# A change to a kernel

A Trainium2 kernel in raw Bass for eight cores. Each change is traced through the code before it is run; then its result is given, and at the end why.

## The inputs

From the reference program:

~~~python
D_MODEL = 2048
BATCH = 32
SEQ = 256
DEPTH = 2
DEC_BATCH = 4
DEC_SEQ = 1024
PAST_LEN = 256
GRID_W = 64
N_BRANCH = 4
BRANCH_W = D_MODEL // 2
QK_NOPE = 128
QK_ROPE = 64
V_HEAD = 128
N_HEADS = BRANCH_W // V_HEAD
Q_LORA = 512
KV_LORA = 256
ROPE_BASE = 10000.0
Q_BLOCK = 128
SHORT_K = 3
POOL_WINDOWS = (2, 4, 8, 16)
POOL_GROUPS = 4
POOL_GW = BRANCH_W // POOL_GROUPS
CONF_K = 31
EPS = 1e-6
SEG_SIZES = (Q_LORA, KV_LORA + QK_ROPE, BRANCH_W,
             BRANCH_W, BRANCH_W, BRANCH_W, BRANCH_W,
             BRANCH_W, BRANCH_W,
             2 * BRANCH_W, BRANCH_W,
             N_BRANCH * D_MODEL)
IN_COLS = Q_LORA + KV_LORA + QK_ROPE + 10 * BRANCH_W + N_BRANCH * D_MODEL
kernel_name = "hybrid_mla_conv_pool_conformer_diffusion_step"
def setup_inputs(seed: int = 0) -> dict:
    key = jax.random.key(seed)
    ks = jax.random.split(key, 26)
    f32 = jnp.float32
    nrm = lambda k, shape, s: jax.random.normal(k, shape, f32) * s
    D, W = D_MODEL, BRANCH_W
    return {
        'x_prompt': nrm(ks[0], (BATCH, SEQ, D), 1.0),
        'x_sample': nrm(ks[1], (DEC_BATCH, DEC_SEQ, D), 1.0),
        'cache_kv': nrm(ks[2], (DEC_BATCH, DEPTH, PAST_LEN, KV_LORA + QK_ROPE), 1.0),
        'c': nrm(ks[3], (DEC_BATCH, D), 1.0),
        'c_ctx': nrm(ks[4], (D,), 1.0),
        'w_ada': nrm(ks[5], (DEPTH, D, 3 * D), 0.5 * D ** -0.5),
        'b_ada': nrm(ks[6], (DEPTH, 3 * D), 0.02),
        'norm_w': 1.0 + nrm(ks[7], (DEPTH, D), 0.05),
        'w_in': nrm(ks[8], (DEPTH, D, IN_COLS), D ** -0.5),
        'q_norm_w': 1.0 + nrm(ks[9], (DEPTH, Q_LORA), 0.05),
        'w_qb': nrm(ks[10], (DEPTH, Q_LORA, N_HEADS * (QK_NOPE + QK_ROPE)), Q_LORA ** -0.5),
        'kv_norm_w': 1.0 + nrm(ks[11], (DEPTH, KV_LORA), 0.05),
        'w_kvb': nrm(ks[12], (DEPTH, KV_LORA, N_HEADS * (QK_NOPE + V_HEAD)), KV_LORA ** -0.5),
        'conv3_w': nrm(ks[13], (DEPTH, SHORT_K, W), SHORT_K ** -0.5),
        'conv3_b': nrm(ks[14], (DEPTH, W), 0.02),
        'pool_w': nrm(ks[15], (DEPTH, POOL_GROUPS, POOL_GW, POOL_GW), POOL_GW ** -0.5),
        'pool_scale': 1.0 + nrm(ks[16], (DEPTH, W), 0.05),
        'dw_w': nrm(ks[17], (DEPTH, CONF_K, W), CONF_K ** -0.5),
        'dw_b': nrm(ks[18], (DEPTH, W), 0.02),
        'cln_w': 1.0 + nrm(ks[19], (DEPTH, W), 0.05),
        'cln_b': nrm(ks[20], (DEPTH, W), 0.02),
        'w_bproj': nrm(ks[21], (DEPTH, N_BRANCH, W, D), W ** -0.5),
        'w_out': nrm(ks[22], (DEPTH, D, D), D ** -0.5),
        'final_norm_w': 1.0 + nrm(ks[23], (D,), 0.05),
    }
~~~

## The kernel

This version passes the check below. Parts that the changes do not touch are left out, as marked.

~~~python
import contextlib
import numpy as np
import concourse.bass as bass
import concourse.mybir as mybir
from concourse.bass_utils import run_bass_kernel_spmd
F32, BF16 = mybir.dt.float32, mybir.dt.bfloat16
AF = mybir.ActivationFunctionType
ALU = mybir.AluOpType
AX = mybir.AxisListType
D = 2048
W = 1024
T = 1024
# ... lines 13 to 55 left out
class Queue:
    def __init__(self, eng, sems):
        self.eng, self.sems = eng, sems
        self.cnt = [0] * len(sems)
        self.ev = [None] * len(sems)
# ... lines 61 to 73 left out
class Ctx:
    def __init__(self, nc, es):
# ... lines 76 to 79 left out
        self.dve = Eng(nc.vector, sem("s_dve"))
        self.pool = Eng(nc.gpsimd, sem("s_pool"))
        self.sp = Eng(nc.sync, sem("s_sp"))
        self.qs = Queue(self.sp, [sem(f"qs{i}") for i in range(16)])
        self.qg = Queue(self.pool, [sem(f"qg{i}") for i in range(16)])
        self.alt = 0
    def _deps(self, eng, reads, writes):
        need = {}
        def add(ev):
# ... lines 89 to 92 left out
        for t in reads:
            for ev in t.w.values():
                add(ev)
            if t.excl:
                for ev in t.r.values():
                    if ev.sem is not eng.sem:
                        add(ev)
        for t in writes:
            for ev in t.w.values():
                add(ev)
            for ev in t.r.values():
                add(ev)
        for ev in need.values():
            eng.wait(ev)
    def _commit(self, ev, reads, writes):
        k = id(ev.sem)
        for t in reads:
            t.r[k] = ev
        for t in writes:
            t.w = {k: ev}
            t.r = {}
    def op(self, eng, reads, writes, emit):
        reads, writes = _tl(reads), _tl(writes)
        self._deps(eng, reads, writes)
        ins = emit()
# ... lines 118 to 124 stand in the diff
            writes = writes + out.t
            oap = out.ap
        if isinstance(in_, View):
            reads = reads + in_.t
            iap = in_.ap
        self._deps(q.eng, reads, writes)
        s = q.n % len(q.sems)
# ... lines 132 to 138 stand in the diff
        k = id(ev.sem)
        for t in reads:
            t.r[k] = ev
        for t in writes:
            t.w[k] = ev
            t.r = {}
    def dmas(self, q, pairs):
        reads = _tl([i for _, i in pairs])
        writes = _tl([o for o, _ in pairs])
        self._deps(q.eng, reads, writes)
        evs = []
        for o, i in pairs:
            s = q.n % len(q.sems)
            if q.ev[s] is not None:
                q.eng.wait(q.ev[s])
            q.cnt[s] += 16
            q.eng.h.dma_start(out=o.ap, in_=i.ap).then_inc(q.sems[s], 16)
            ev = Ev(q.sems[s], q.cnt[s])
# ... lines 157 to 159 left out
        for t in writes:
# ... lines 161 to 166 left out
    def mm(self, out, pairs, extra=None):
        reads = [p[0] for p in pairs] + [p[1] for p in pairs]
        n = len(pairs)
        def emit():
            ins = None
            for i, (l, r) in enumerate(pairs):
                ins = self.nc.tensor.matmul(out.ap, lhsT=l.ap, rhs=r.ap, start=(i == 0), stop=(i == n - 1))
            return ins
        self.op(self.pe, reads, [out], emit)
    def tr(self, out, in_, ident):
        self.op(self.pe, [in_, ident], [out], lambda: self.nc.tensor.transpose(out.ap, in_.ap, ident.ap))
    def trs(self, outs_ins, ident):
        def emit():
            ins = None
            for o, i in outs_ins:
                ins = self.nc.tensor.transpose(o.ap, i.ap, ident.ap)
            return ins
        self.op(self.pe, [i for _, i in outs_ins] + [ident], [o for o, _ in outs_ins], emit)
    def actf(self, out, in_, func, bias=None, scale=1.0, accum=None):
        reads = [in_]
        kw = {}
        if isinstance(bias, View):
            reads.append(bias)
            kw["bias"] = bias.ap
        elif bias is not None:
            kw["bias"] = bias
        if isinstance(scale, View):
            reads.append(scale)
            kw["scale"] = scale.ap
        else:
            kw["scale"] = scale
        writes = [out]
        if accum is not None:
            writes.append(accum)
            kw["accum_out"] = accum.ap
        self.op(self.act, reads, writes, lambda: self.nc.scalar.activation(out=out.ap, in_=in_.ap, func=func, **kw))
    def tt(self, out, a, b, op, eng=None):
        eng = eng or self.dve
        self.op(eng, [a, b], [out], lambda: eng.h.tensor_tensor(out=out.ap, in0=a.ap, in1=b.ap, op=op))
    def ts(self, out, a, s1, s2, op0, op1=None, eng=None):
        eng = eng or self.dve
        reads = [a]
# ... lines 209 to 218 left out
    def stt(self, out, a, s, b, op0, op1):
        reads = [a, b]
        sv = s
        if isinstance(s, View):
            reads.append(s)
            sv = s.ap
        self.op(self.dve, reads, [out], lambda: self.nc.vector.scalar_tensor_tensor(out=out.ap, in0=a.ap, scalar=sv, in1=b.ap, op0=op0, op1=op1))
    def copy(self, out, in_, scale=None):
        self.alt ^= 1
        if self.alt:
            self.actf(out, in_, AF.Copy, scale=(1.0 if scale is None else scale))
        elif scale is None:
            self.op(self.dve, [in_], [out], lambda: self.nc.vector.tensor_copy(out=out.ap, in_=in_.ap))
        else:
            self.ts(out, in_, scale, None, ALU.mult)
# ... lines 234 to 241 left out
        self.t = es.enter_context(nc.sbuf_tensor("arena", [128, self.ng * self.G], F32))
        self.gr = [TObj() for _ in range(self.ng)]
        self.free = [True] * self.ng
# ... lines 245 to 249 left out
    def alloc(self, nbytes, soft=False, weight=False, low=False):
        n = -(-nbytes // (self.G * 4))
        if n % 4 == 0 and (n > 4 or low):
            starts = range(0, self.ng - n + 1, 16 if n % 16 == 0 else 8 if n % 8 == 0 else 4)
        else:
            starts = range(self.ng - n, -1, -1)
        for g0 in starts:
            if all(self.free[g0:g0 + n]):
                for j in range(g0, g0 + n):
                    self.free[j] = False
                self.peak = max(self.peak, self.ng - sum(self.free))
                b = Buf(self, g0, n)
                b.weight = weight
                self.ws.note(n * self.G * 4, weight)
                return b
        if soft:
            return None
        raise RuntimeError(f"arena full: want {nbytes}, free {self.nfree()}")
# ... lines 268 to 275 left out
    def free(self):
        self.a.release(self)
    def v(self, dt, w0, w1, pattern=None, parts=128, p0=0, **kw):
        G = self.a.G
        base = self.g0 * G
        if dt == BF16:
            ap = self.a.t[p0:p0 + parts, base:base + self.n * G].bitcast(BF16)[:, w0:w1]
            f0, f1 = w0 // 2, (w1 + 1) // 2
        else:
            ap = self.a.t[p0:p0 + parts, base + w0:base + w1]
            f0, f1 = w0, w1
        if pattern:
            ap = ap.rearrange(pattern, **kw)
        ts = self.a.gr[self.g0 + f0 // G: self.g0 + (f1 - 1) // G + 1]
        return View(ap, ts)
class Chunked:
    def __init__(self, arena, dt, nch, n):
        self.dt, self.nch, self.n = dt, nch, n
        self.b = arena.alloc(nch * n * (2 if dt == BF16 else 4))
    def ch(self, c, t0=0, t1=None, parts=128, pattern=None, p0=0, **kw):
        t1 = self.n if t1 is None else t1
        return self.b.v(self.dt, c * self.n + t0, c * self.n + t1, pattern=pattern, parts=parts, p0=p0, **kw)
    def all(self, c0=0, c1=None, parts=128, p0=0):
        c1 = self.nch if c1 is None else c1
        return self.b.v(self.dt, c0 * self.n, c1 * self.n, pattern="p (c n) -> p c n", parts=parts, p0=p0, c=c1 - c0)
    def free(self):
        self.b.free()
class Chunks:
    def __init__(self, arena, dt, nch, n):
        self.arena, self.dt, self.nch, self.n = arena, dt, nch, n
        self.b = [None] * nch
    def ch(self, c, t0=0, t1=None, parts=128, p0=0, **kw):
        if self.b[c] is None:
            self.b[c] = self.arena.alloc(self.n * (2 if self.dt == BF16 else 4), low=True)
        t1 = self.n if t1 is None else t1
        return self.b[c].v(self.dt, t0, t1, parts=parts, p0=p0, **kw)
    def drop(self, c):
        if self.b[c] is not None:
            self.b[c].free()
            self.b[c] = None
    def free(self):
        for c in range(self.nch):
            self.drop(c)
class Fill:
# ... lines 320 to 328 left out
    def run(self, ns):
        self.owed += ns
        while self.owed > 0:
            cost = self.step()
            if cost is None:
                self.owed = 0.0
                return
            self.owed -= cost
# ... lines 337 to 339 left out
class Psum:
# ... lines 341 to 347 left out
    def alloc(self):
        b0 = self.ring[self.pos % len(self.ring)]
        self.pos = (self.pos + 1) % len(self.ring)
        return PB(self, b0, 1)
    def use(self, ring):
        self.ring, self.pos = list(ring), 0
class PB:
    def __init__(self, ps, b0, nb):
        self.ps, self.b0, self.nb = ps, b0, nb
    def v(self, n0=0, n1=512, parts=128, p0=0, dt=F32, pattern=None, **kw):
        base = self.b0 * 512
        if dt == BF16:
            ap = self.ps.t[p0:p0 + parts, base:base + self.nb * 512].bitcast(BF16)[:, n0:n1]
        else:
            ap = self.ps.t[p0:p0 + parts, base + n0:base + n1]
        if pattern:
            ap = ap.rearrange(pattern, **kw)
        return View(ap, self.ps.banks[self.b0:self.b0 + self.nb])
# ... lines 366 to 369 left out
    def v(self, *idx):
        ap = self.t[idx] if idx else self.t[:]
        return View(ap, [self.o])
# ... lines 373 to 395 left out
    def __init__(self, cx, arena, spec_of, plan=None):
        self.cx, self.arena, self.spec_of = cx, arena, spec_of
# ... lines 398 to 402 left out
        arena.ws = self
# ... lines 404 to 440 left out
def sub(v, ap):
    return View(ap, v.t)
class StopBuild(Exception):
    pass
def build_program(dbg=None, stop=None, plan=None):
    nc = bass.Bass("TRN2", target_bir_lowering=False)
    di = lambda n, s: nc.dram_tensor(n, s, F32, kind="ExternalInput").ap()
    do = lambda n, s: nc.dram_tensor(n, s, F32, kind="ExternalOutput").ap()
    TG = (1024, 512)
    xin = [di("x0", [TG[0], D]), di("x1", [TG[1], D])]
    cache = di("cache", [2, 256, 320])
    condT = di("condT", [128, 32])
# ... lines 453 to 460 stand in the diff
    w_out = di("w_out", [2, 4, 128, 16 * 512])
    pvec = di("pvec", [2, 128, NPV])
    dwt = di("dwt", [2, 128, 64 * 40])
    fnw = di("fnw", [1, D])
    consts = di("consts", [128, 512])
    rope = di("rope", [4, 64, T])
    invcs = [di("invc0", [4, TG[0]]), di("invc1", [4, TG[1]])]
    kmask = di("kmask", [4, 1280])
    flag = di("flag", [128, 1])
    selrow_h = di("selrow_h", [2, 256])
    qsel = di("qsel", [4, 1024])
    youts = [do("y0", [TG[0], D]), do("y1", [TG[1], D])]
    kv_os = [do("kv_o0", [4, 2, 256, 320]), do("kv_o1", [2, 2, 256, 320])]
    scr = [[nc.dram_tensor(f"scr{l}_{g}", [TG[g], D], F32, kind="Internal").ap() for g in range(2)] for l in range(2)]
    dbg_out = {}
    with contextlib.ExitStack() as es:
        cx = Ctx(nc, es)
        ps = Psum(nc, es)
        st = Stats(nc, es)
        cst = Small(nc, es, "cst", [128, 512], F32)
        identb = Small(nc, es, "identb", [128, 128], BF16)
# ... lines 482 to 494 left out
        arena = Arena(nc, es, (nfree - 2048) // 4)
        def spec_of(key):
            kind, l = key[0], key[1]
            flat = lambda ap, k: ap.rearrange("p (k n) -> p k n", k=k)
            if kind == "ada":
                return flat(w_ada[l, key[2]][:, key[3] * 2048:(key[3] + 1) * 2048], 4), 4, 512
# ... lines 501 to 513 stand in the diff
                return flat(pool_w[l], 8), 8, 256
            if kind == "bp":
                j, i = key[3], key[4]
                return flat(w_bproj[l, i * 16 + j], 8), 8, 128
            if kind == "wout":
                h_ = key[4]
                return flat(w_out[l, key[3]][:, h_ * 2048:(h_ + 1) * 2048], 4), 4, 512
# ... lines 521 to 523 left out
        ones = sub(cst.v(), cst.t[:, 128:256])
        ident2 = sub(cst.v(), cst.t[0:2, 0:2])
        cx.dma(cx.qs, cst.v(), consts)
        for l in range(2):
            cx.dma(cx.qs, pvs[l].v(), pvec[l])
        cx.dma(cx.qs, cond_f.v(), condT)
        cx.memset(epsT.v(), EPS)
        cx.memset(epsQ.v(), EPS * 192.0)
        for l in range(2):
            cx.ts(halves[l].v(), sub(pvs[l].v(), pvs[l].t[:, PV["pscale"]:PV["pscale"] + 8]), 0.5, None, ALU.mult)
        cx.dma(cx.qs, flagT.v(), flag)
# ... lines 535 to 547 left out
        def run_ada(l):
# ... lines 549 to 562 left out
            def columns(nb, br):
                brv = br.v(F32, 0, 512, parts=2)
                pt = ps.alloc()
# ... lines 566 to 570 left out
            for nb in range(12):
# ... lines 572 to 574 left out
                wq = [ws.next(("ada", l, nb, q_), look=8) for q_ in range(4)]
# ... lines 576 to 598 left out
        MM = 215.0
# ... lines 600 to 605 left out
        def modulate(l, g, k, out, in_, on_act):
            cnd = g
            amod, shiftT = amods[l], shiftTs[l]
            a_ = sub(amod.v(), amod.t[:, cnd * 16 + k:cnd * 16 + k + 1])
# ... lines 610 to 614 left out
        def start_N(ada):
            T, NT = TG[0], TG[0] // 128
            hT = Chunks(arena, BF16, 16, T)
# ... lines 618 to 624 left out
            for tt in range(NT):
# ... lines 626 to 629 left out
                for kq in range(4):
# ... lines 631 to 633 left out
                    dv = xT.all(kq * 4, kq * 4 + 4)
# ... lines 635 to 643 left out
        def phaseN(l, g, xsrc, xsrc_t):
            T = TG[g]
            NT = T // 128
            NB, NX = 2, 2 if (l, g) == (1, 1) else 4
            hT = Chunks(arena, BF16, 16, T)
# ... lines 649 to 686 left out
        def run_group(l, g, hT, xsrc, xsrc_t, ydst, ydst_t, kvdst, tick, pre_o, tick_o):
            GEN = (g == 0)
            T = TG[g]
            NH, NT = T // 512, T // 128
# ... lines 691 to 693 left out
            KOFF = 256 if GEN else 0
# ... lines 695 to 700 left out
            SL = lambda th: (th * 512, th * 512 + 512)
            def proj(wv, M, th):
                pb = ps.alloc()
                cx.mm(pb.v(0, 512, parts=M),
                      [(sub(wv, wv.ap[:, k, 0:M]), hT.ch(k, th * 512, th * 512 + 512)) for k in range(16)])
                return pb
# ... lines 707 to 715 left out
            def halo(buf):
                if not GEN:
                    return
                v = buf.v(F32, 0, nseq * WP, pattern="p (s l) -> p s l", s=nseq)
                cx.ts(sub(v, v.ap[:, 0:nseq - 1, PAD + L:PAD + L + PAD]), sub(v, v.ap[:, 1:nseq, PAD:PAD + PAD]), flagT.v(), None, ALU.mult)
                cx.ts(sub(v, v.ap[:, 1:nseq, 0:PAD]), sub(v, v.ap[:, 0:nseq - 1, L:L + PAD]), flagT.v(), None, ALU.mult)
# ... lines 722 to 725 left out
            def low(name, c, dst):
                wb, wv = ws.next(("win", l, g, name, c))
                for th in range(NH):
                    pb = proj(wv, 128, th)
                    cx.copy(dst.ch(c, *SL(th)), pb.v())
                wb.free()
            qa = Chunks(arena, F32, 4, T)
            ckv = Chunks(arena, F32, 2, T)
            kpf = Chunked(arena, F32, 1, T)
# ... lines 735 to 768 stand in the diff
                def rms(src, nch, scale, eps, apply):
                    for th in range(NH):
                        sqs = []
                        for c in range(nch):
# ... lines 773 to 781 stand in the diff
                        for sq in sqs:
                            sq.free()
                        yield
                        cx.recip(rv, rv)
                        for c in range(nch):
# ... lines 787 to 789 left out
                def ap_q(c, th, rv):
                    cx.stt(qn.ch(c, *SL(th)), qa.ch(c, *SL(th)), pcol("qnw", c), rv, ALU.mult, ALU.mult)
                ckn = Chunks(arena, F32, 2, T)
                def ap_kv(c, th, rv):
                    cx.stt(ckn.ch(c, *SL(th)), ckv.ch(c, *SL(th)), pcol("kvnw", c), rv, ALU.mult, ALU.mult)
                    cx.actf(ckb.ch(c, KOFF + th * 512, KOFF + th * 512 + 512), ckn.ch(c, *SL(th)), AF.Copy)
                yield from rms(qa, 4, 192.0 / 512, epsQ, ap_q)
                qa.free()
                yield from rms(ckv, 2, 1.0 / 256, epsT, ap_kv)
                ckv.free()
                for th in range(NH):
                    dst = kpT.ch(0, KOFF + th * 512, KOFF + th * 512 + 512, parts=64)
                    kf = kpf.ch(0, *SL(th), parts=64)
# ... lines 803 to 818 stand in the diff
                        cx.memset(sub(cvs[i], cvs[i].ap[:, 320:384]), 0.0)
                        cx.dma(cx.qs, sub(cvs[i], cvs[i].ap[:, 0:320]), cache[l, i * 128:(i + 1) * 128, :])
                    yield
                    for i in range(2):
                        pb = ps.alloc()
                        cx.trs([(pb.v(j * 128, j * 128 + 128), sub(cvs[i], cvs[i].ap[:, j * 128:j * 128 + 128])) for j in range(3)], ident)
                        for j in range(2):
                            cx.copy(ckb.ch(j, i * 128, i * 128 + 128), pb.v(j * 128, j * 128 + 128))
                        cx.copy(kpT.ch(0, i * 128, i * 128 + 128, parts=64), pb.v(256, 384, parts=64))
                        cbs[i].free()
                    yield
                for tt in range(NT):
                    pb = ps.alloc()
                    cx.trs([(pb.v(0, 128), ckn.ch(0, tt * 128, tt * 128 + 128)),
                            (pb.v(128, 256), ckn.ch(1, tt * 128, tt * 128 + 128))], ident)
                    cx.tr(pb.v(256, 320), kpf.ch(0, tt * 128, tt * 128 + 128, parts=64), sub(ident, ident.ap[0:64, 0:64]))
                    ob = arena.alloc(320 * 4)
                    cx.copy(ob.v(F32, 0, 320), pb.v(0, 320))
                    s_, r_ = tt // 2, (tt % 2) * 128
                    cx.dma(cx.qs, kvdst[s_, l, r_:r_ + 128, :], ob.v(F32, 0, 320), writes=[kv_t])
                    ob.free()
                    if tt % 2 == 1:
                        yield
                ckn.free()
                kpf.free()
# ... lines 844 to 850 stand in the diff
            ups = [arena.alloc(8 * NM * 2) for _ in range(2)]
            for b_ in ups:
                cx.memset(b_.v(BF16, 0, 8 * NM), 0.0)
            upps = [arena.alloc(8 * NM * 2) for _ in range(2)]
            vpp = arena.alloc(8 * NX * 4)
# ... lines 856 to 858 left out
            cx.dma(cx.qs, tabs[0].v(F32, 0, 320), dwt[l][:, 0:320])
            def phv(buf):
                return buf.v(BF16, 0, 8 * NM, pattern="p (h s m) -> p h s m", h=8, s=nseq)
# ... lines 862 to 865 left out
            def d_stage1(c):
# ... lines 867 to 869 left out
                if c < 7:
                    cx.dma(cx.qs, tabs[(c + 1) % 2].v(F32, 0, 320), dwt[l][:, (c + 1) * 320:(c + 2) * 320])
                wb, wv = ws.next(("win", l, g, "glub", c))
# ... lines 873 to 878 left out
                wb, wv = ws.next(("win", l, g, "glua", c))
# ... lines 880 to 901 left out
                wb, wv = ws.next(("win", l, g, "gd", c))
                for th in range(NH):
                    pb = proj(wv, 128, th)
                    cx.actf(yD.ch(c, *SL(th)), pb.v(), AF.Silu)
                wb.free()
                next(side_gen, None)
            def d_stage2(c):
                wt, upp = wts[c % 2], upps[c % 2]
                BB = 512 // NX
                for b0 in range(0, 8, BB):
                    acc = ps.alloc()
                    for b in range(b0, b0 + BB):
                        uv = upp.v(BF16, b * NM, b * NM + NM, pattern="p (s m) -> p s m", s=nseq)
                        cx.mm(acc.v((b - b0) * NX, (b - b0 + 1) * NX, pattern="p (s m) -> p s m", s=nseq),
                              [(wt.v(BF16, (b * 5 + d) * 128, (b * 5 + d + 1) * 128), sub(uv, uv.ap[:, :, d:d + 32])) for d in range(5)])
                    bias = sub(pv.v(), pv.t[:, PV["dwb"] + c * 8 + b0:PV["dwb"] + c * 8 + b0 + BB].unsqueeze(2).broadcast_to([128, BB, NX]))
                    cx.tt(vpp.v(F32, b0 * NX, (b0 + BB) * NX, pattern="p (b x) -> p b x", b=BB),
                          acc.v(pattern="p (b x) -> p b x", b=BB), bias, ALU.add)
                vs, vt_ = v_scr[g][c % 2]
                cx.dma(cx.qs, vs.rearrange("(b p x) -> p b x", b=8, p=128), vpp.v(F32, 0, 8 * NX, pattern="p (b x) -> p b x", b=8), writes=[vt_])
                cx.dma(cx.qs, vv.ch(c), vs.rearrange("(c x) -> c x", c=128), reads=[vt_])
            def half(view, th):
                return sub(view, view.ap.rearrange("p (h x) -> p h x", h=8)[:, :, th * 64:th * 64 + 64])
# ... lines 925 to 931 stand in the diff
                    d_stage1(c + 1)
                d_stage2(c)
                if c > 0:
                    d_sq(c - 1)
            d_sq(7)
            for u_ in ups + upps + wts + tabs + [vpp]:
                u_.free()
            for _ in side_gen:
                pass
            def ln():
# ... lines 942 to 959 stand in the diff
                for c in range(8):
                    for th, (_, _, mean, rstd) in enumerate(state):
                        t1 = arena.alloc(2048)
                        tv1 = t1.v(F32, 0, 512)
                        cx.tt(h8(tv1), half(vv.ch(c), th), h8(mean), ALU.subtract)
                        cx.tt(tv1, tv1, rstd, ALU.mult)
                        cx.actf(tv1, tv1, AF.Silu, bias=pcol("clnb", c), scale=pcol("clnw", c))
                        yd = sub(yD.ch(c), yD.ch(c, *SL(th)).ap.rearrange("p (x h) -> p x h", h=8))
                        cx.tt(yd, sub(tv1, tv1.ap.rearrange("p (h x) -> p x h", h=8)), yd, ALU.mult)
                        t1.free()
                        yield
                    vv.drop(c)
# ... lines 972 to 975 left out
            yA = Chunks(arena, BF16, 8, T)
            yB = Chunks(arena, BF16, 8, T)
            yC = Chunks(arena, BF16, 8, T)
            def gen_ga():
                for c in range(8):
                    wb, wv = ws.next(("win", l, g, "ga", c))
# ... lines 982 to 997 left out
            def gen_b():
# ... lines 999 to 1001 left out
                def front(c):
                    cxp = cxps[c % 2]
                    cgs = [arena.alloc(2048) for _ in range(NH)]
                    wb, wv = ws.next(("win", l, g, "cg", c))
# ... lines 1006 to 1011 left out
                    wb, wv = ws.next(("win", l, g, "xc", c))
# ... lines 1013 to 1025 left out
                def back(c):
                    wb, wv = ws.next(("win", l, g, "bg", c))
# ... lines 1028 to 1034 left out
                    wb, wv = ws.next(("win", l, g, "gb", c))
# ... lines 1036 to 1053 left out
            def gen_c():
# ... lines 1055 to 1060 left out
                def xp(c):
                    wb, wv = ws.next(("win", l, g, "xp", c))
# ... lines 1063 to 1068 left out
                def gc(c):
                    wb, wv = ws.next(("win", l, g, "gc", c))
# ... lines 1071 to 1078 left out
                def stage2(c, icb):
# ... lines 1080 to 1083 left out
                    cur, oth, half = bufB, bufC, 1
# ... lines 1085 to 1107 left out
                for gi in range(4):
                    yield from xp(gi * 2)
                    if gi > 0:
                        flush()
                        stage3(gi - 1)
                        yield 4 * NH * MM
# ... lines 1114 to 1124 left out
                for b_ in bufAs + gsets + [bufB, bufC, pw_b, icb, pooled]:
                    b_.free()
                yield 4 * NH * MM
            fill = Fill([gen_ga(), gen_b(), gen_c()])
            Lk = 1280 if GEN else 256
            nkt = Lk // 128
            NQ = 1 if GEN else 2
            QB = 4 if GEN else 2
# ... lines 1133 to 1172 stand in the diff
            wkv_b, wkv = ws.next(("wkvb", l, g))
            kTn = Chunks(arena, BF16, 8, LK)
            for h in range(8):
                k0 = 0
                while k0 < LK:
                    n = min(512, LK - k0)
                    pb = ps.alloc()
                    cx.mm(pb.v(0, n), [(sub(wkv, wkv.ap[:, c, h * 256:h * 256 + 128]), ckb.ch(c, k0, k0 + n)) for c in range(2)])
                    cx.copy(kTn.ch(h, k0, k0 + n), pb.v(0, n))
                    k0 += n
                next(ln_gen, None)
            NKT = LK // 128
            Vt = Chunks(arena, BF16, NKT, 1024)
            vch = lambda hv_, kt, a0, a1: Vt.ch(hv_ * (NKT // 2) + kt // 2, (kt % 2) * 512 + a0, (kt % 2) * 512 + a1)
            wkv4 = wkv.ap.rearrange("p c (h t d) -> p c h t d", h=8, t=2)
            for kt in range(NKT):
                for hv_ in range(2):
                    pb = ps.alloc()
                    cx.mm(pb.v(0, 512, pattern="p (h d) -> p h d", h=4),
                          [(ckb.ch(c, kt * 128, kt * 128 + 128), sub(wkv, wkv4[:, c, hv_ * 4:hv_ * 4 + 4, 1, :])) for c in range(2)])
                    cx.copy(vch(hv_, kt, 0, 512), pb.v())
                next(ln_gen, None)
            wkv_b.free()
            ckb.free()
            for _ in ln_gen:
                pass
            while fill.gens and len(fill.gens) == 3:
                fill.step()
# ... lines 1201 to 1210 stand in the diff
                S = Ss[i % len(Ss)]
                for q in range(NQ):
                    q0 = qbase + (b0 + q) * 128
                    k0 = 0
                    while k0 < Lk:
                        n = min(512, Lk - k0)
                        o = q * Lk + k0
                        cx.mm(S.v(o, o + n), [(qTn.ch(h, q0, q0 + 128), kTn.ch(h, kb0 + k0, kb0 + k0 + n)),
                                              (qTp.ch(h, q0, q0 + 128, parts=68), kpT.ch(0, kb0 + k0, kb0 + k0 + n, parts=68))])
                        k0 += n
                if qbase + (b0 + NQ) * 128 == T:
                    for x_ in (qTn, qTp, kTn):
                        x_.drop(h)
            def stage_x(i):
                P = Pb[i % 2].v(BF16, 0, NQ * Lk)
                S = Ss[i % len(Ss)]
                if NQ == 1:
                    nmx, rsum = st.get(), st.get()
                    cx.op(cx.dve, [S.v(0, Lk)], [nmx], lambda: nc.vector.tensor_reduce(
                        out=nmx.ap, in_=S.v(0, Lk).ap, axis=AX.X, op=ALU.max, negate=True))
                    cx.actf(P, S.v(0, Lk), AF.Exp, bias=nmx, accum=rsum)
                else:
                    nmx, rsum = st.get2(), st.get2()
                    cx.op(cx.dve, [S.v(0, NQ * Lk)], [nmx], lambda: nc.vector.tensor_reduce(
                        out=nmx.ap, in_=S.v(0, NQ * Lk, pattern="p (q k) -> p q k", q=NQ).ap, axis=AX.X, op=ALU.max, negate=True))
                    for q in range(NQ):
                        cx.actf(sub(P, P.ap[:, q * Lk:(q + 1) * Lk]), S.v(q * Lk, (q + 1) * Lk), AF.Exp,
                                bias=sub(nmx, nmx.ap[:, q:q + 1]), accum=sub(rsum, rsum.ap[:, q:q + 1]))
                state[i] = (P, rsum)
            def stage_n(i):
                P, rsum = state[i]
                cx.recip(rsum, rsum)
                for q in range(NQ):
                    Pq = sub(P, P.ap[:, q * Lk:(q + 1) * Lk])
                    cx.ts(Pq, Pq, sub(rsum, rsum.ap[:, q:q + 1]), None, ALU.mult)
# ... lines 1246 to 1263 stand in the diff
                t0 = qbase + (b0 + NQ - QB) * 128
                po = ps.alloc()
                cx.mm(po.v(0, nq), [(vch(h // 4, kb0 // 128 + kt, (h % 4) * 128, (h % 4) * 128 + 128), PTb.ch(kt, 0, nq)) for kt in range(nkt)])
                cx.tt(yA.ch(h, t0, t0 + nq), po.v(0, nq), yA.ch(h, t0, t0 + nq), ALU.mult)
                if h == 3 and t0 + nq == T:
                    for kt in range(NKT // 2):
                        Vt.drop(kt)
# ... lines 1271 to 1284 stand in the diff
                b_.free()
            fill.drain()
            ps.use(range(8))
            ys = [yA, yB, yC, yD]
            if not GEN:
                pre_o()
            mg = Chunks(arena, BF16, 16, T)
            for j in range(16):
                mg.ch(j)
            for j in range(16):
# ... lines 1295 to 1297 left out
                for th in range(NH):
                    sl = (th * 512, th * 512 + 512)
                    pbufs = []
                    for i in range(4):
                        (gb_, gw), (bb_, bw) = wl[i]
                        pg = proj(gw, 128, th)
                        po = ps.alloc()
                        cx.mm(po.v(), [(sub(bw, bw.ap[:, c, :]), ys[i].ch(c, *sl)) for c in range(8)])
# ... lines 1306 to 1393 left out
        try:
            ada0, ada1 = run_ada(0), run_ada(1)
            hT = start_N(ada0)
            order = [(0, 0), (0, 1), (1, 0), (1, 1)]
            for idx, (l, g) in enumerate(order):
# ... lines 1399 to 1414 left out
                src, src_t = srcs(l, g)
                dst = scr[0][g] if l == 0 else youts[g]
                run_group(l, g, hT, src, src_t, dst, scr_t[0][g], kv_os[g], tick, pre_o, tick_o)
                if "gen" in nxt:
                    drain(nxt["gen"])
                    hT = nxt["hT"]
# ... lines 1421 to 1443 left out
        one, zero = np.ones((64, n), np.float32), np.zeros((64, n), np.float32)
# ... lines 1445 to 1475 left out
def _pvec(norm_w, q_norm_w, kv_norm_w, conv3_w, conv3_b, pool_scale, dw_w, dw_b, cln_w, cln_b):
    out = np.zeros((2, 128, NPV), np.float32)
    fm = lambda v: np.ascontiguousarray(v.reshape(-1, 128).T)
    for l in range(2):
# ... lines 1480 to 1483 left out
        o[:, PV["c3w"]:PV["c3w"] + 24] = conv3_w[l].reshape(3, 8, 128).transpose(2, 1, 0).reshape(128, 24)
        o[:, PV["c3b"]:PV["c3b"] + 8] = fm(conv3_b[l])
        o[:, PV["pscale"]:PV["pscale"] + 8] = fm(pool_scale[l])
        o[:, PV["dwb"]:PV["dwb"] + 64] = np.repeat(dw_b[l].reshape(64, 16).T, 8, axis=0)
# ... lines 1488 to 1490 left out
def _phases(dw_w):
    out = np.zeros((2, 16, 8, 64, 5, 8), np.float32)
    for l in range(2):
        w = dw_w[l].reshape(31, 64, 16)
        for ph in range(8):
            for dm in range(5):
                for po in range(8):
                    k = 8 * (dm - 2) + ph - po + 15
                    if 0 <= k < 31:
                        out[l, :, ph, :, dm, po] = w[k].T
    return np.ascontiguousarray(out.reshape(2, 128, 64 * 40))
# ... lines 1502 to 1514 stand in the diff
           conv3_w, conv3_b, pool_w, pool_scale, dw_w, dw_b, cln_w, cln_b, w_bproj, w_out, final_norm_w, _dbg=None, _stop=None, _ncores=8):
    A = lambda v: np.ascontiguousarray(np.asarray(v, dtype=np.float32))
    x_prompt, x_sample, cache_kv, c, c_ctx = map(A, (x_prompt, x_sample, cache_kv, c, c_ctx))
    key = (tuple(sorted(_dbg)) if _dbg else None, _stop)
    if key not in _CACHE:
# ... lines 1520 to 1529 left out
    shared = dict(**_weights(*map(A, (w_ada, w_in, w_qb, w_kvb, pool_w, w_bproj, w_out))), b_ada=A(b_ada),
                  dwt=_phases(A(dw_w)), pvec=_pvec(*map(A, (norm_w, q_norm_w, kv_norm_w, conv3_w, conv3_b, pool_scale, dw_w, dw_b, cln_w, cln_b))),
                  fnw=A(final_norm_w).reshape(1, D), consts=consts, selrow_h=sel, invc1=_invc(256, 512), qsel=qsel)
# ... lines 1533 to 1576 left out
~~~

## The check

Each version is built for the chip and then run in the instruction-level simulator with its race detector on. The run must end, and the outputs must be finite and agree with the reference within bounds. A version can fail by a data race, a semaphore race, a deadlock, NaN or inf, wrong values, a read of memory that it has not written, or a refusal by the build. The simulator fills memory that was never written with NaN and refuses most reads of bytes that still belong to an earlier tile.

## Change 1, to the kernel above

~~~diff
--- before.py
+++ after.py
@@ -118,7 +118,7 @@
         eng.count += 1
         ins.then_inc(eng.sem, 1)
         self._commit(Ev(eng.sem, eng.count), reads, writes)
-    def dma(self, q, out, in_, reads=(), writes=()):
+    def dma(self, q, out, in_, reads=(), writes=(), transpose=False):
         reads, writes = _tl(reads), _tl(writes)
         oap, iap = out, in_
         if isinstance(out, View):
@@ -132,7 +132,10 @@
         if q.ev[s] is not None:
             q.eng.wait(q.ev[s])
         q.cnt[s] += 16
-        q.eng.h.dma_start(out=oap, in_=iap).then_inc(q.sems[s], 16)
+        if transpose:
+            q.eng.h.dma_start_transpose(out=oap, in_=iap).then_inc(q.sems[s], 16)
+        else:
+            q.eng.h.dma_start(out=oap, in_=iap).then_inc(q.sems[s], 16)
         ev = Ev(q.sems[s], q.cnt[s])
         q.ev[s] = ev
         q.n += 1
@@ -453,8 +456,8 @@
     w_ada = di("w_ada", [2, 12, 128, 16 * 512])
     b_ada = di("b_ada", [2, 3 * D])
     w_in = di("w_in", [2, NBLK, 128, 16 * 128])
-    w_kpe = di("w_kpe", [2, 128, 16 * 64])
-    w_qb = di("w_qb", [2, 128, 4 * 1536])
+    w_kpe = di("w_kpe", [2, 128, 16 * 128])
+    w_qb = di("w_qb", [2, 128, 4 * 2048])
     w_kvb = di("w_kvb", [2, 128, 2 * 2048])
     pool_w = di("pool_w", [2, 128, 8 * 256])
     w_bproj = di("w_bproj", [2, 64, 128, 8 * 128])
@@ -501,13 +504,13 @@
             if kind == "win":
                 name = key[3]
                 if name == "kpe":
-                    return flat(w_kpe[l], 16), 16, 64
+                    return flat(w_kpe[l], 16), 16, 128
                 if name == "mg":
                     j, i = key[4], key[5]
                     return flat(w_in[l, WBLK["mg"] + i * 16 + j], 16), 16, 128
                 return flat(w_in[l, WBLK[name] + key[4]], 16), 16, 128
             if kind == "wqb":
-                return flat(w_qb[l], 4), 4, 1536
+                return flat(w_qb[l], 4), 4, 2048
             if kind == "wkvb":
                 return flat(w_kvb[l], 2), 2, 2048
             if kind == "poolw":
@@ -735,34 +738,21 @@
             for c in range(4):
                 low("qa", c, qa)
             wb, wv = ws.next(("win", l, g, "kpe"))
-            if GEN:
-                kps = Chunked(arena, F32, 1, T)
-                ksw_b = arena.alloc(16 * 64 * 2)
-                ksw = ksw_b.v(BF16, 0, 16 * 64, pattern="p (k d) -> p k d", k=16)
-                for blk, srcb in ((0, 16), (16, 0), (32, 48), (48, 32)):
-                    cx.op(cx.dve, [wv], [ksw], lambda blk=blk, srcb=srcb: nc.vector.tensor_copy(
-                        out=ksw.ap[:, :, blk:blk + 16], in_=wv.ap[:, :, srcb:srcb + 16]))
+            KP = 128 if GEN else 64
             for th in range(NH):
-                pb = proj(wv, 64, th)
-                cx.actf(kpf.ch(0, *SL(th), parts=64), pb.v(0, 512, parts=64), AF.Copy)
+                pb = proj(wv, KP, th)
+                cx.actf(kpf.ch(0, *SL(th), parts=KP), pb.v(0, 512, parts=KP), AF.Copy)
+            wb.free()
             for c in range(2):
                 low("ckv", c, ckv)
-            if GEN:
-                for th in range(NH):
-                    pb = ps.alloc()
-                    cx.mm(pb.v(0, 512, parts=64), [(sub(ksw, ksw.ap[:, k, :]), hT.ch(k, th * 512, th * 512 + 512)) for k in range(16)])
-                    cx.copy(kps.ch(0, *SL(th), parts=64), pb.v(0, 512, parts=64))
-                ksw_b.free()
-            wb.free()
             qn = Chunks(arena, BF16, 4, T)
             ckb = Chunked(arena, BF16, 2, LK)
             kpT = Chunked(arena, BF16, 1, LK)
             if GEN:
                 cx.dma(cx.qg, kpT.ch(0, p0=64, parts=4), kmask)
-                rp = arena.alloc(2 * T * 4)
-                rpv = [rp.v(F32, i * T, (i + 1) * T, parts=64) for i in range(2)]
-                for i in range(2):
-                    cx.dma(cx.qs, rpv[i], rope[2 + i])
+                rp = arena.alloc(T * 4)
+                rpv = rp.v(F32, 0, T)
+                cx.dma(cx.qs, rpv, rope[2:4].rearrange("a p t -> (a p) t"))
             else:
                 cx.memset(kpT.all(p0=64, parts=4), 0.0)
             def side():
@@ -773,9 +763,11 @@
                             sq = arena.alloc(2048)
                             cx.actf(sq.v(F32, 0, 512), src.ch(c, *SL(th)), AF.Square)
                             sqs.append(sq)
+                        for sq in sqs[1:]:
+                            cx.tt(sqs[0].v(F32, 0, 512), sqs[0].v(F32, 0, 512), sq.v(F32, 0, 512), ALU.add)
                         yield
                         pb = ps.alloc()
-                        cx.mm(pb.v(), [(ones, sq.v(F32, 0, 512)) for sq in sqs])
+                        cx.mm(pb.v(), [(ones, sqs[0].v(F32, 0, 512))])
                         rb = arena.alloc(2048)
                         rv = rb.v(F32, 0, 512)
                         cx.actf(rv, pb.v(), AF.Sqrt, bias=eps.v(), scale=scale)
@@ -803,16 +795,13 @@
                     if not GEN:
                         cx.op(cx.dve, [kf], [dst], lambda: nc.vector.tensor_copy(out=dst.ap, in_=kf.ap))
                     else:
-                        kw = kps.ch(0, *SL(th), parts=64)
                         t1 = arena.alloc(2048)
-                        tv = t1.v(F32, 0, 512, parts=64)
-                        cx.tt(tv, kf, sub(rpv[0], rpv[0].ap[:, th * 512:th * 512 + 512]), ALU.mult)
-                        cx.tt(kw, kw, sub(rpv[1], rpv[1].ap[:, th * 512:th * 512 + 512]), ALU.mult)
-                        cx.tt(dst, tv, kw, ALU.add)
+                        tv = t1.v(F32, 0, 512)
+                        cx.tt(tv, kpf.ch(0, *SL(th)), sub(rpv, rpv.ap[:, th * 512:th * 512 + 512]), ALU.mult)
+                        cx.tt(dst, sub(tv, tv.ap[0:64, :]), sub(tv, tv.ap[64:128, :]), ALU.add)
                         t1.free()
                     yield
                 if GEN:
-                    kps.free()
                     cbs = [arena.alloc(384 * 4) for _ in range(2)]
                     cvs = [b_.v(F32, 0, 384) for b_ in cbs]
                     for i in range(2):
@@ -844,7 +833,7 @@
             side_gen = side()
             yD = Chunks(arena, BF16, 8, T)
             vv = Chunks(arena, F32, 8, T)
-            vq = Chunks(arena, F32, 8, T)
+            sv, sq = Chunks(arena, F32, 1, T), Chunks(arena, F32, 1, T)
             SM = 36
             NM = nseq * SM
             NX = nseq * 32
@@ -925,7 +914,14 @@
             def h8(view):
                 return sub(view, view.ap.rearrange("p (h x) -> p h x", h=8))
             def d_sq(c):
-                cx.actf(vq.ch(c), vv.ch(c), AF.Square)
+                if c == 0:
+                    cx.actf(sq.ch(0), vv.ch(0), AF.Square)
+                    return
+                t1 = arena.alloc(T * 4)
+                cx.actf(t1.v(F32, 0, T), vv.ch(c), AF.Square)
+                cx.tt(sv.ch(0), vv.ch(0) if c == 1 else sv.ch(0), vv.ch(c), ALU.add)
+                cx.tt(sq.ch(0), sq.ch(0), t1.v(F32, 0, T), ALU.add)
+                t1.free()
             d_stage1(0)
             for c in range(8):
                 if c + 1 < 8:
@@ -942,18 +938,19 @@
                 state = []
                 for th in range(NH):
                     p1 = ps.alloc()
-                    cx.mm(h8(p1.v()), [(ones, half(vv.ch(c), th)) for c in range(8)])
+                    cx.mm(h8(p1.v()), [(ones, half(sv.ch(0), th))])
                     mb, rb = arena.alloc(2048), arena.alloc(2048)
                     mean, rstd = mb.v(F32, 0, 512), rb.v(F32, 0, 512)
                     cx.actf(mean, p1.v(), AF.Copy, scale=1.0 / W)
                     p2 = ps.alloc()
-                    cx.mm(h8(p2.v()), [(ones, half(vq.ch(c), th)) for c in range(8)])
+                    cx.mm(h8(p2.v()), [(ones, half(sq.ch(0), th))])
                     cx.tt(rstd, mean, mean, ALU.mult)
                     cx.stt(rstd, p2.v(), 1.0 / W, rstd, ALU.mult, ALU.subtract)
                     cx.actf(rstd, rstd, AF.Sqrt, bias=epsT.v(), scale=1.0)
                     state.append((mb, rb, mean, rstd))
                     yield
-                vq.free()
+                sv.free()
+                sq.free()
                 for _, _, _, rstd in state:
                     cx.recip(rstd, rstd)
                 yield
@@ -1133,40 +1130,30 @@
             wqb_b, wq = ws.next(("wqb", l, g))
             qTn = Chunks(arena, BF16, 8, T)
             qTp = Chunks(arena, BF16, 8, T)
-            if GEN:
-                wsw_b = arena.alloc(4 * 8 * 64 * 2)
-                wsw = wsw_b.v(BF16, 0, 4 * 512, pattern="p (c h d) -> p c h d", c=4, h=8)
-                wq4 = wq.ap.rearrange("p c (h d) -> p c h d", h=8)
-                for blk, srcb in ((0, 16), (16, 0), (32, 48), (48, 32)):
-                    cx.op(cx.dve, [wq], [wsw], lambda blk=blk, srcb=srcb: nc.vector.tensor_copy(
-                        out=wsw.ap[:, :, :, blk:blk + 16], in_=wq4[:, :, :, 128 + srcb:128 + srcb + 16]))
             for h in range(8):
                 cx.dma(cx.qg, qTp.ch(h, p0=64, parts=4), qsel[:, 0:T])
                 for th in range(NH):
                     sl = slice(th * 512, th * 512 + 512)
                     pb = ps.alloc()
-                    cx.mm(pb.v(), [(sub(wq, wq.ap[:, c, h * 192:h * 192 + 128]), qn.ch(c, *SL(th))) for c in range(4)])
+                    cx.mm(pb.v(), [(sub(wq, wq.ap[:, c, h * 256:h * 256 + 128]), qn.ch(c, *SL(th))) for c in range(4)])
                     cx.actf(qTn.ch(h, *SL(th)), pb.v(), AF.Copy)
                     pb2 = ps.alloc()
-                    cx.mm(pb2.v(0, 512, parts=64), [(sub(wq, wq.ap[:, c, h * 192 + 128:h * 192 + 192]), qn.ch(c, *SL(th))) for c in range(4)])
+                    KP = 128 if GEN else 64
+                    cx.mm(pb2.v(0, 512, parts=KP), [(sub(wq, wq.ap[:, c, h * 256 + 128:h * 256 + 128 + KP]), qn.ch(c, *SL(th))) for c in range(4)])
                     if not GEN:
                         cx.op(cx.dve, [pb2.v()], [qTp.ch(h, *SL(th), parts=64)],
                               lambda h=h, th=th, pb2=pb2: nc.vector.tensor_copy(out=qTp.ch(h, *SL(th), parts=64).ap, in_=pb2.v(0, 512, parts=64).ap))
                     else:
-                        pb3 = ps.alloc()
-                        cx.mm(pb3.v(0, 512, parts=64), [(sub(wsw, wsw.ap[:, c, h, :]), qn.ch(c, *SL(th))) for c in range(4)])
-                        t1, t2 = arena.alloc(2048), arena.alloc(2048)
-                        cx.tt(t1.v(F32, 0, 512, parts=64), pb2.v(0, 512, parts=64), sub(rpv[0], rpv[0].ap[:, sl]), ALU.mult)
-                        cx.tt(t2.v(F32, 0, 512, parts=64), pb3.v(0, 512, parts=64), sub(rpv[1], rpv[1].ap[:, sl]), ALU.mult)
-                        cx.tt(qTp.ch(h, *SL(th), parts=64), t1.v(F32, 0, 512, parts=64), t2.v(F32, 0, 512, parts=64), ALU.add)
+                        t1 = arena.alloc(2048)
+                        tv = t1.v(F32, 0, 512)
+                        cx.tt(tv, pb2.v(), sub(rpv, rpv.ap[:, sl]), ALU.mult)
+                        cx.tt(qTp.ch(h, *SL(th), parts=64), sub(tv, tv.ap[0:64, :]), sub(tv, tv.ap[64:128, :]), ALU.add)
                         t1.free()
-                        t2.free()
                     fill.run(16 * MM)
                     next(ln_gen, None)
             qn.free()
             wqb_b.free()
             if GEN:
-                wsw_b.free()
                 rp.free()
             Pb = [arena.alloc(NQ * Lk * 2) for _ in range(2)]
             PTb = Chunked(arena, BF16, nkt, QB * 128)
@@ -1201,10 +1188,9 @@
             items = [(0, 0, h, q) for h in range(8) for q in range(8)] if GEN else [(s * 256, s * 256, h, 0) for s in range(nseq) for h in range(8)]
             n_it = len(items)
             GRP = QB // NQ
-            ps.use([5, 6, 7] if GEN else [3, 4, 5, 6, 7])
+            ps.use([3, 4, 5, 6, 7] if GEN else [2, 3, 4, 5, 6, 7])
             Ss = [PB(ps, 0, 3)] if GEN else [PB(ps, 0, 1), PB(ps, 1, 1)]
-            PTB = (3, 4) if GEN else (2,)
-            per = (48 * NH * 16 + 16 * NH) * MM / n_it
+            per = (48 * NH * 16 + 16 * NH) * MM / (n_it + 1)
             state = {}
             def stage_s(i):
                 qbase, kb0, h, b0 = items[i]
@@ -1246,18 +1232,10 @@
             def stage_t(i):
                 P, _ = state.pop(i)
                 qi = i % GRP
-                for k8 in range(0, nkt, 8):
-                    n8 = min(8, nkt - k8)
-                    pt = PB(ps, PTB[k8 // 8], 1)
-                    cx.trs([(pt.v((j * NQ + q) * 128, (j * NQ + q + 1) * 128, dt=BF16), sub(P, P.ap[:, q * Lk + (k8 + j) * 128:q * Lk + (k8 + j + 1) * 128]))
-                            for j in range(n8) for q in range(NQ)], identb.v())
-                    ptv = pt.v(0, n8 * NQ * 128, dt=BF16, pattern="p (k q) -> p k q", k=n8)
-                    dstv = PTb.all(k8, k8 + n8)
-                    dst = sub(dstv, dstv.ap[:, :, qi * NQ * 128:(qi + 1) * NQ * 128])
-                    if k8 == 0:
-                        cx.actf(dst, ptv, AF.Copy)
-                    else:
-                        cx.op(cx.dve, [ptv], [dst], lambda: nc.vector.tensor_copy(out=dst.ap, in_=ptv.ap))
+                dv = PTb.all()
+                for q in range(NQ):
+                    c0 = (qi * NQ + q) * 128
+                    cx.dma(cx.qs, sub(dv, dv.ap[:, :, c0:c0 + 128]), sub(P, P.ap[:, q * Lk:(q + 1) * Lk]), transpose=True)
             def stage_v(i):
                 qbase, kb0, h, b0 = items[i]
                 nq = QB * 128
@@ -1271,14 +1249,15 @@
             stage_s(0)
             for i in range(n_it):
                 stage_x(i)
-                fill.run(0.6 * per)
-                stage_n(i)
-                fill.run(0.4 * per)
+                fill.run(0.3 * per)
                 if i >= 1 and i % GRP == 0:
                     stage_v(i - 1)
+                fill.run(0.3 * per)
+                stage_n(i)
+                stage_t(i)
+                fill.run(0.4 * per)
                 if i + 1 < n_it:
                     stage_s(i + 1)
-                stage_t(i)
             fill.run(2 * 16 * MM)
             stage_v(n_it - 1)
             for b_ in Pb + [PTb, qTn, qTp, kpT, kTn, Vt]:
@@ -1502,13 +1481,18 @@
 def _cols(w, n):
     l, r, c = w.shape
     return np.ascontiguousarray(w.reshape(l, r // 128, 128, c // n, n).transpose(0, 3, 2, 1, 4)).reshape(l, c // n, 128, (r // 128) * n)
+def _swapped(w):
+    return np.concatenate([w, w[..., 16:32], w[..., 0:16], w[..., 48:64], w[..., 32:48]], axis=-1)
+def _heads(w):
+    w = w.reshape(2, 512, 8, 192)
+    return np.concatenate([w[..., :128], _swapped(w[..., 128:])], axis=-1).reshape(2, 512, 2048)
 def _rows(w):
     l, r, c = w.shape
     return np.ascontiguousarray(w.reshape(l, r // 128, 128, c).transpose(0, 2, 1, 3)).reshape(l, 128, (r // 128) * c)
 def _weights(w_ada, w_in, w_qb, w_kvb, pool_w, w_bproj, w_out):
     k0, k1 = SEG["kpe"], SEG["ga"]
     return dict(w_ada=_cols(w_ada, 512), w_in=np.concatenate([_cols(w_in[:, :, :k0], 128), _cols(w_in[:, :, k1:], 128)], axis=1),
-                w_kpe=_rows(w_in[:, :, k0:k1]), w_qb=_rows(w_qb), w_kvb=_rows(w_kvb), pool_w=_rows(pool_w.reshape(2, 1024, 256)),
+                w_kpe=_rows(_swapped(w_in[:, :, k0:k1])), w_qb=_rows(_heads(w_qb)), w_kvb=_rows(w_kvb), pool_w=_rows(pool_w.reshape(2, 1024, 256)),
                 w_bproj=_cols(w_bproj.reshape(8, W, D), 128).reshape(2, 64, 128, 1024), w_out=_cols(w_out, 512))
 _CACHE = {}
 def kernel(x_prompt, x_sample, cache_kv, c, c_ctx, w_ada, b_ada, norm_w, w_in, q_norm_w, w_qb, kv_norm_w, w_kvb,
~~~

### Trace

1. The diff, hunk by hunk.
- `dma`: new flag `transpose`, which issues `dma_start_transpose` on the same semaphores `q.sems[s]`, +16.
- `w_kpe` grows to 16*128 columns and `w_qb` to 4*2048; `spec_of` follows.
- kpe: `kps` and `ksw` go; `proj(wv, KP, th)` with KP=128 for g=0; `wb.free()` moves up; `rp` becomes one [128, T] view `rpv`.
- `rms`: squares summed on VectorE into `sqs[0]`, one matmul.
- key rope: one multiply on 128 partitions into `tv`, then an add of `tv.ap[0:64]` and `tv.ap[64:128]`.
- `vq` is replaced by `sv`, `sq`; `d_sq` accumulates; `ln` reads one chunk each.
- query rope: head stride 256, `wsw`, `pb3`, `t2` go; the same add of two halves of `tv`.
- PSUM ring widens to banks 3-7 or 2-7; `PTB` goes; `per` is rescaled.
- `stage_t`: a DMA transpose from `P` into `PTb` on `cx.qs`.
- attention loop reordered; host `_swapped`, `_heads`.

2. Weight layouts. Does the host order match the removed swap? The old copy put source 16:32 at 0:16, 0:16 at 16:32, 48:64 at 32:48, 32:48 at 48:64. `_swapped` appends `w[..., 16:32], w[..., 0:16], w[..., 48:64], w[..., 32:48]`, the same order, giving 128 columns. `_heads` gives 128+128=256 per head, 8*256=2048. For h=0 the slices are 0:128 and 128:256; for h=7, 1792:1920 and 1920:2048. For g=1, KP=64 takes the unswapped 64. The indices agree with the declarations.

3. kpe projection. `proj` takes `wv.ap[:, k, 0:128]` and writes one bank, 128 partitions by 512 fp32. The copy fills all 128 partitions of `kpf` for g=0. `wb.free()` now comes right after the matmuls; `op` has committed the PE read on the granules, so a later writer waits through `for ev in t.r.values(): add(ev)` in `_deps`. `rope[2:4]` flattened to `(a p) t` puts `rope[2]` on partitions 0-63 and `rope[3]` on 64-127, matching the plain and swapped halves; the DMA is recorded as writer of `rpv`.

4. `rms`. For `qa`, `sqs` has 4 entries, so three adds run: 0+=1, 0+=2, 0+=3; for `ckv`, one add. Each reads ScalarE results and the preceding add's output; `_deps` adds `t.w` events for reads without the `ev.sem is not eng.sem` filter, which stands only in the `excl` branch. The body of `add` (lines 89 to 92) is left out. All inputs start at partition 0. The name `sq` is assigned inside `rms`, so it is local there and distinct from the new `sq` of `run_group`. The sum is unchanged.

5. Key rope add. For g=0, th=0: `cx.tt(tv, kpf.ch(0, *SL(th)), sub(rpv, ...), ALU.mult)` has two SBUF inputs, both from partition 0, all 128 partitions written in step 3. Next comes `cx.tt(dst, sub(tv, tv.ap[0:64, :]), sub(tv, tv.ap[64:128, :]), ALU.add)`. `tt` emits `eng.h.tensor_tensor(out=..., in0=a.ap, in1=b.ap, ...)` with `eng = self.dve`. `tv = t1.v(F32, 0, 512)` is a view of the SBUF tensor `arena`. So `in0` starts at SBUF partition 0 and `in1` at SBUF partition 64. Is that operand pair legal? The Trainium skill, "VectorE: DVE Perf Modes", states that the compiler back end compares the start partitions of the SBUF inputs of `tensor_tensor` and refuses the instruction with NCC_IBIR297 when they differ. The exemption it names covers only `scalar_tensor_tensor` and `tensor_tensor_scan` with a pointer scalar in PSUM. The removed form `cx.tt(dst, tv, kw, ALU.add)` had both inputs at partition 0. The arithmetic is right, but 0 differs from 64, and group order `(0, 0)` comes first, so the instruction is always emitted. This is a refusal at build.

6. Query rope add. `cx.tt(tv, pb2.v(), sub(rpv, rpv.ap[:, sl]), ALU.mult)` takes one PSUM input and one SBUF input, which is allowed, and `pb2` is written on all 128 partitions when KP=128. The following `cx.tt(qTp.ch(h, *SL(th), parts=64), sub(tv, tv.ap[0:64, :]), sub(tv, tv.ap[64:128, :]), ALU.add)` repeats the pair of step 5, for h=0..7 and th=0..1: 16 instructions per layer. The same page warns that such an instruction can hang the engine with a later VectorE instruction that does not wait on it; that comes only after a build that succeeds.

7. `d_sq`. c=0: `sq = vv0²`. c=1: `sv = vv0 + vv1`, `sq += vv1²`. c=2: `sv += vv2`. c=7 via `d_sq(7)`: the last terms. The loop calls `d_sq(c - 1)` for c=1..7, so 0..6, each after `d_stage2` of that chunk has issued the DMA into `vv.ch(c)`, whose event is in `t.w`. `sv` is first written at c=1 and first read at c=2. `vv.drop(c)` comes later, in `ln`. Both sums cover eight chunks, and the arena need falls from 8 chunks to 2 plus `t1`.

8. PSUM ring. For g=0, `Ss` holds banks 0-2 and the ring 3-7; for g=1, banks 0-1 and ring 2-7. Banks 3, 4 and 2 belonged to `PTB`, now unused. No overlap with `S` arises.

9. `stage_t`. The transpose is issued from `nc.sync`, bf16, 128 partitions, into SBUF; the Trainium skill, "DMA: Bandwidth & Descriptors", asks for a hardware queue, a 2-byte dtype and an SBUF destination, and warns of two transposing streams; only `cx.qs` transposes. Offsets `c0*2` = 0, 256, 512, 768 bytes are 32-byte aligned. How a [128, 1280] source maps to a [128, 10, 128] destination the Trainium skill does not say. The removed waits (PE on `P`, copies on `pt`) are replaced by the DMA's `_deps`.

10. Loop order, g=0, GRP=4. i=0..3 write columns 0, 128, 256, 384 of `PTb`; all share granules, so each DMA waits on earlier entries of `t.w`. At i=4, `stage_v(3)` reads `PTb` after waiting on all `t.w` events, then `stage_t(4)` waits on that PE read before `t.r = {}`. `stage_x(i+2)` rewrites `Pb[i % 2]` after `t.r[k] = ev` of the DMA. `stage_s(i+1)` waits on the readers of `S`. At i=63, `stage_v(63)` follows the loop. These accesses are ordered.

11. Weighing. Steps 2-4, 7, 8 and 10 close. Step 9 leaves the transpose mapping open, which could give a refusal or wrong values. Steps 5 and 6 show a `tensor_tensor` with SBUF inputs at partitions 0 and 64, certain on every schedule and met at build, before any simulation. The forecast is a refusal by the build.

Verdict before the run: the build refuses it (chance of passing: 12 in 100).

### Result

The version failed with a data race.

~~~text
RaceCondition: Serialization hazard (Vector (DVE) instruction with SBUF inputs in different quadrants then Vector (DVE) read through the second SBUF read interface): the earlier instruction is DVE instruction #173 and engine DVE is only synchronized with DVE instructions through #172 when the current instruction issues; the earlier instruction's two SBUF tensor inputs start in different quadrants (groups of 32 partitions), the current one has two SBUF tensor inputs or may run in a two-port perf mode (trn2: and reads a quadrant of the earlier one's second input), and the engine does not wait until it is empty before any instruction after the earlier one, the current one included: it can hang.
Earlier instruction:
I-2328 : DVE TensorTensor out=[dt.bfloat16@arena_set+101888:[[102400, 64], [1, 512]]] in=[dt.float32@arena_set+49664:[[51200, 64], [1, 512]], dt.float32@arena_set+3326464:[[51200, 64], [1, 512]]] op=AluOpType.add  update:S[s_dve]++1
Current instruction:
I-2330 : DVE TensorTensor out=[dt.bfloat16@arena_set+28672:[[102400, 128], [1, 2560]]] in=[dt.float32@cst_set+384:[[512, 128], [0, 20], [1, 128]], dt.float32@arena_set+50176:[[51200, 128], [8, 20], [0, 16], [1, 8]]] op=AluOpType.mult  update:S[s_dve]++1
~~~

## Trying a fix

Step 5 found the pair, expecting a build refusal; step 6 named the hang reported. Earlier I-2328 is step 5's key add: 3326464 - 49664 = 64 * 51200, or 64 partitions. Current I-2330 reads all 128. Both rope adds need both products at partition 0; multiplying each half separately supplies that.

~~~diff
--- before.py
+++ after.py
@@ -797,8 +797,11 @@
                     else:
                         t1 = arena.alloc(2048)
-                        tv = t1.v(F32, 0, 512)
-                        cx.tt(tv, kpf.ch(0, *SL(th)), sub(rpv, rpv.ap[:, th * 512:th * 512 + 512]), ALU.mult)
-                        cx.tt(dst, sub(tv, tv.ap[0:64, :]), sub(tv, tv.ap[64:128, :]), ALU.add)
+                        t2 = arena.alloc(2048)
+                        tv, tw = t1.v(F32, 0, 512, parts=64), t2.v(F32, 0, 512, parts=64)
+                        cx.tt(tv, kf, sub(rpv, rpv.ap[0:64, th * 512:th * 512 + 512]), ALU.mult)
+                        cx.tt(tw, kpf.ch(0, *SL(th), parts=64, p0=64), sub(rpv, rpv.ap[64:128, th * 512:th * 512 + 512]), ALU.mult)
+                        cx.tt(dst, tv, tw, ALU.add)
                         t1.free()
+                        t2.free()
                     yield
                 if GEN:
@@ -1146,8 +1149,11 @@
                     else:
                         t1 = arena.alloc(2048)
-                        tv = t1.v(F32, 0, 512)
-                        cx.tt(tv, pb2.v(), sub(rpv, rpv.ap[:, sl]), ALU.mult)
-                        cx.tt(qTp.ch(h, *SL(th), parts=64), sub(tv, tv.ap[0:64, :]), sub(tv, tv.ap[64:128, :]), ALU.add)
+                        t2 = arena.alloc(2048)
+                        tv, tw = t1.v(F32, 0, 512, parts=64), t2.v(F32, 0, 512, parts=64)
+                        cx.tt(tv, pb2.v(0, 512, parts=64), sub(rpv, rpv.ap[0:64, sl]), ALU.mult)
+                        cx.tt(tw, pb2.v(0, 512, parts=64, p0=64), sub(rpv, rpv.ap[64:128, sl]), ALU.mult)
+                        cx.tt(qTp.ch(h, *SL(th), parts=64), tv, tw, ALU.add)
                         t1.free()
+                        t2.free()
                     fill.run(16 * MM)
                     next(ln_gen, None)
~~~

The key multiplies pair SBUF inputs at 0 with 0 and 64 with 64, the query multiplies take one input from PSUM, and both adds read partition 0 only, so no patched instruction can start the hazard. Each site takes 2048 more arena bytes, while rp alone shrank by 4096. The larger risk is the transpose of step 9, which the first failure may have hidden: its mapping into the strided PTb is still untested. Chance of passing: 62 in 100.

The patched version passed the check.

The pass shows that with both rope adds patched the check meets no further instance, and that the outputs agree with the reference with the transpose kept. Both adds were patched at once, so the run does not show that the query add would have been reported too. The patched version was not run on a chip. The patch cures the fault. It gives up the full-width multiply: three VectorE instructions per rope block, not two. "Both rope adds need both products at partition 0" is too strict: both inputs need only start in the same quadrant. That I-2328 is "step 5's key add" is likely; it rests on left-out lines.

## Why change 1 failed

By the message and the Trainium skill, "VectorE: DVE Perf Modes", a VectorE instruction with two SBUF tensor inputs that start in different quadrants can hang with a later one that reads a quadrant of its second input through the second SBUF read interface, as a second SBUF tensor input or in a two-port perf mode. A wait on the first, an explicit drain or a held instruction after the first, up to and including the later one, prevents it. `_deps` adds waits only for shared buffers. Before the change, `cx.tt(dst, tv, kw, ALU.add)` read both inputs from partition 0. By that page a chip can hang.

The trace in hindsight. Step 5 found the right operand pair but closed with "This is a refusal at build", and step 11 called it "met at build, before any simulation". Both assumed that this build applies the back end's start-partition check; no printed line shows that, and the build accepted the add. Step 6 named the real hazard, then set it aside: "that comes only after a build that succeeds".

No step tested the hang condition at the key rope add. `side` yields soon after it, so other VectorE work can follow. The printed `d_sq` adds, with two SBUF inputs over 128 partitions and no use of `tv`, already showed later work with a second input in those quadrants, whose waits should have been checked. That supported a hazard report as a strong second outcome.

The transpose mapping that step 9 left open did no harm: the patched version keeps it and agrees with the reference in the simulator.

To carry over. When a change gives a VectorE instruction two SBUF tensor inputs that start in different quadrants, do not stop at an expected build refusal. Also look for later VectorE instructions that read a quadrant of its second input, either as their own second SBUF tensor input or in a two-port perf mode, and check that a wait on it, an explicit drain or a held instruction comes in time.
